# A change to a kernel

A Trainium2 kernel in Tile. Each change is traced through the code before it is run; then its result is given, and at the end why.

## The inputs

From the reference program:

~~~python
D_MODEL = 1024
BATCH = 1
SEQ = 2048
DEPTH = 1
DEC_BATCH = 8
DEC_SEQ = 16
PAST_LEN = 512
CHUNK = 64
Q_BLOCK = 128
N_HEADS_A = 4
HEAD_DIM_A = 64
WIDTH_A = N_HEADS_A * 2 * HEAD_DIM_A
N_HEADS_B = 8
HEAD_DIM_B = 64
WIDTH_B = N_HEADS_B * HEAD_DIM_B
IN_WIDTH = 4 * WIDTH_A + 4 * WIDTH_B + 2 * D_MODEL
ROPE_THETA = 10000.0
NORM_EPS = 1e-6
kernel_name = 'streaming_diff_stickbreak_hybrid'
_drawn_inputs = setup_inputs
def setup_inputs(seed: int = 0) -> dict:
    key = jax.random.key(seed)
    ks = jax.random.split(key, 24)
    f32 = jnp.float32
    nrm = lambda k, shape, s=1.0: (jax.random.normal(k, shape, f32) * s)
    return {
        'x_prompt': nrm(ks[0], (BATCH, SEQ, D_MODEL)),
        'x_sample': nrm(ks[1], (DEC_BATCH, DEC_SEQ, D_MODEL)),
        'c_prompt': nrm(ks[2], (BATCH, D_MODEL)),
        'c_sample': nrm(ks[3], (DEC_BATCH, D_MODEL)),
        'cache_a_k': nrm(ks[4], (DEPTH, DEC_BATCH, PAST_LEN, N_HEADS_A, 2, HEAD_DIM_A)),
        'cache_a_v': nrm(ks[5], (DEPTH, DEC_BATCH, PAST_LEN, N_HEADS_A, 2 * HEAD_DIM_A)),
        'cache_b_k': nrm(ks[6], (DEPTH, DEC_BATCH, PAST_LEN, N_HEADS_B, HEAD_DIM_B)),
        'cache_b_v': nrm(ks[7], (DEPTH, DEC_BATCH, PAST_LEN, N_HEADS_B, HEAD_DIM_B)),
        'norm_g': 1.0 + nrm(ks[8], (DEPTH, D_MODEL), 0.1),
        'w_ada': nrm(ks[9], (DEPTH, D_MODEL, 3 * D_MODEL), 0.5 * D_MODEL ** -0.5),
        'b_ada': nrm(ks[10], (DEPTH, 3 * D_MODEL), 0.02),
        'w_in': nrm(ks[11], (DEPTH, D_MODEL, IN_WIDTH), D_MODEL ** -0.5),
        'lambda_q1': nrm(ks[12], (DEPTH, HEAD_DIM_A), 0.1),
        'lambda_k1': nrm(ks[13], (DEPTH, HEAD_DIM_A), 0.1),
        'lambda_q2': nrm(ks[14], (DEPTH, HEAD_DIM_A), 0.1),
        'lambda_k2': nrm(ks[15], (DEPTH, HEAD_DIM_A), 0.1),
        'subln_g': 1.0 + nrm(ks[16], (DEPTH, 2 * HEAD_DIM_A), 0.1),
        'w_branch_a': nrm(ks[17], (DEPTH, WIDTH_A, D_MODEL), WIDTH_A ** -0.5),
        'w_branch_b': nrm(ks[18], (DEPTH, WIDTH_B, D_MODEL), WIDTH_B ** -0.5),
        'w_out': nrm(ks[19], (DEPTH, D_MODEL, D_MODEL), D_MODEL ** -0.5),
        'final_g': 1.0 + nrm(ks[20], (D_MODEL,), 0.1),
    }
def setup_inputs(seed=0):
    import zlib
    import numpy as np
    out = dict(_drawn_inputs(seed))
    spreads = {}
    factors = {'lambda_q1': 4.805,
     'lambda_q2': 200.0,
     'lambda_k2': 3.5,
     'subln_g': 3.066,
     'cache_b_k': 2.897}
    for name, (base, spread) in spreads.items():
        noise = np.random.default_rng([zlib.crc32(name.encode()), seed]).standard_normal(out[name].shape)
        drawn = base * np.exp(spread * noise) if base else spread * noise
        out[name] = jnp.asarray(drawn.astype(out[name].dtype))
    for name, factor in factors.items():
        out[name] = (out[name] * factor).astype(out[name].dtype)
    return out
~~~

## The kernel

This version passes the check below. Parts that the changes do not touch are left out, as marked.

~~~python
import math
from contextlib import ExitStack
import numpy as np
import concourse.bass as bass
import concourse.tile as tile
from concourse import mybir
from concourse._compat import with_exitstack
F32 = mybir.dt.float32
F16 = mybir.dt.float16
BF16 = mybir.dt.bfloat16
I32 = mybir.dt.int32
AF = mybir.ActivationFunctionType
# ... lines 13 to 15 left out
P = 128
# ... lines 17 to 19 left out
NB = 8
NS = 16
PAST = 512
NT = SEQ // P
# ... lines 24 to 28 left out
SEG = 8
# ... lines 30 to 43 left out
Q_BUFS = 6
# ... lines 45 to 51 left out
C_MA = C_ID + 128
C_MB = C_MA + 64
# ... lines 54 to 57 left out
def shape_constants():
    half = 32
    inv = (10000.0 ** (-np.arange(half, dtype=np.float64) / half)).astype(np.float32)
    pos = np.concatenate([np.arange(SEQ), np.tile(PAST + np.arange(NS), NB)]).astype(np.float32)
# ... lines 62 to 67 left out
    row, col = np.arange(P)[:, None], np.arange(P)[None, :]
    c[: P // 2, C_MA:C_MB] = NEG
    c[:, C_MB:C_MAS] = np.where(col < row, 0.0, NEG)
    c[:, C_MAS:C_MBS] = np.where(col // NS == row // NS, 0.0, NEG)
    c[:, C_MBS:C_SEL] = np.where((col // NS == row // NS) & (col < row), 0.0, NEG)
    c[0, C_SEL : C_SEL + P] = 1.0
    for b in range(NB):
        c[1 + b, C_SEL + P + b * NS : C_SEL + P + (b + 1) * NS] = 1.0
    return c
def interleave(*streams):
    order = []
    for i, pieces in enumerate(streams):
        lo, hi = 0.0, 1.0
        if isinstance(pieces, tuple):
            pieces, lo, hi = pieces
        total = sum(cost for cost, _ in pieces) or 1.0
        done = 0.0
        for j, (cost, fn) in enumerate(pieces):
            order.append((lo + (hi - lo) * (done + cost / 2) / total, i, j, fn))
            done += cost
    for _, _, _, fn in sorted(order, key=lambda e: e[:3]):
        fn()
@with_exitstack
def layer_kernel(ctx: ExitStack, tc: tile.TileContext, a: dict):
    nc = tc.nc
    V, S, G, T = nc.vector, nc.scalar, nc.gpsimd, nc.tensor
    load = nc.sync.dma_start
    last_table = [None]
    def act(**kw):
        i = S.activation(**kw)
        if last_table[0] is not None:
            tc.add_manual_dep(i.ins, last_table[0].ins.name, NOSYNC, reason="table order")
# ... lines 100 to 127 left out
        return x_p[t * P : (t + 1) * P, :] if t < NT else x_s
    def y_rows(t):
        return y_p[t * P : (t + 1) * P, :] if t < NT else y_s
    def out_rows(name, t, lo, n):
        p, s = outs[name]
        return p[t * P : (t + 1) * P, lo : lo + n] if t < NT else s[:, lo : lo + n]
    dram = ctx.enter_context(tc.tile_pool(name="dram", bufs=1, space=bass.MemoryType.DRAM))
    hT_d = [dram.tile([P, w // P, 2, KT, P], F16, name=f"hT_d{g}") for g, (_, w) in enumerate(GROUPS)]
# ... lines 136 to 142 stand in the diff
    tiny = ctx.enter_context(tc.tile_pool(name="tiny", bufs=6))
    unit = ctx.enter_context(tc.tile_pool(name="unit", bufs=2))
    proj = ctx.enter_context(ExitStack())
    c01 = ctx.enter_context(ExitStack())
    wpr = proj.enter_context(tc.tile_pool(name="wpr", bufs=W_BUFS, side="right", reuse_waits="tile"))
    wst = proj.enter_context(tc.tile_pool(name="wst", bufs=2, side="right", reuse_waits="tile"))
    kvp = c01.enter_context(tc.tile_pool(name="kvp", bufs=2))
    stg = c01.enter_context(tc.tile_pool(name="stg", bufs=2))
    BANKS = {"mm": 2, "s": 3, "t": 1, "o": 2}
    def bank(tag, dt=F32):
        return ps.tile([P, 512 if dt == F32 else 1024], dt, tag=tag, name=f"ps_{tag}", bufs=BANKS[tag])
    ident = con.tile([P, P], F32, name="ident")
    load(out=ident, in_=a["shapes"][:, C_ID : C_ID + P])
    sel = con.tile([16, 256], F32, name="sel")
    load(out=sel, in_=a["shapes"][0:16, C_SEL : C_SEL + 256])
    id16 = con.tile([P, P], F16, name="id16")
    V.tensor_copy(out=id16, in_=ident)
    idb = con.tile([P, P], BF16, name="idb")
    V.tensor_copy(out=idb, in_=ident)
    masks = con.tile([P, C_SEL - C_MA], BF16, name="masks")
    mask_a = masks[:, 0:64]
    mask_b = masks[:, C_MB - C_MA : C_MB - C_MA + P]
# ... lines 165 to 170 left out
    def total(col, n=1):
        p = bank("t")
        T.matmul(p[:, 0:n], ones, col, start=True, stop=True)
        return p[:, 0:n]
    def scales(square, pool, name, n=1):
        tag = "sc" if n == 1 else f"sc{n}"
        kw = {} if n == 1 else dict(bufs=1)
        q = tiny.tile([P, n], F32, tag=tag + "_q", name="sc_q", **kw)
        V.tensor_scalar(out=q, in0=square, scalar1=2.0 ** -46, scalar2=None, op0=ALU.max)
        f = tiny.tile([P, n], I32, tag=tag + "_f", name="sc_f", **kw)
        V.tensor_scalar(out=f, in0=q.bitcast(I32), scalar1=24, scalar2=None, op0=ALU.logical_shift_right)
        e = tiny.tile([P, 2 * n], I32, tag=tag + "_e", name="sc_e", **kw)
        V.tensor_scalar(out=e[:, 0:n], in0=f, scalar1=-1.0, scalar2=204.0, op0=ALU.mult, op1=ALU.add)
        V.tensor_scalar(out=e[:, n : 2 * n], in0=f, scalar1=50.0, scalar2=None, op0=ALU.add)
        s = pool.tile([P, 2 * n], I32, tag=name, name=name)
        V.tensor_scalar(out=s, in0=e, scalar1=23, scalar2=None, op0=ALU.logical_shift_left)
        return s.bitcast(F32)
    def rsqrt(sums, n, width, pool, name):
# ... lines 189 to 191 left out
        V.tensor_scalar(out=q, in0=sums, scalar1=1.0 / width, scalar2=EPS, op0=ALU.mult, op1=ALU.add)
        i = tiny.tile([P, m], I32, tag=tag + "_i", name="rs_i", **kw)[:, 0:n]
        V.tensor_scalar(out=i, in0=q.bitcast(I32), scalar1=1, scalar2=None, op0=ALU.logical_shift_right)
        y = pool.tile([P, m], I32, tag=name, name=name)[:, 0:n]
        V.tensor_scalar(out=y, in0=i, scalar1=-1.0, scalar2=1597463007.0, op0=ALU.mult, op1=ALU.add)
        y = y.bitcast(F32)
        t = tiny.tile([P, m], F32, tag=tag + "_t", name="rs_t", **kw)[:, 0:n]
        for _ in range(3):
# ... lines 200 to 204 left out
    def sum_squares(src, n, dst, width=1024):
        for i in range(0, n, width):
            junk = tiny.tile([P, width], F16, tag="junk", name="junk", bufs=1)
            w = min(width, n - i)
            S.activation(out=junk[:, 0:w], in_=src[:, i : i + w], func=AF.Square,
                         accum_out=dst[:, i // width : i // width + 1])
# ... lines 211 to 214 left out
        V.tensor_reduce(out=col, in_=acc[:, 0:n], axis=AX.X, op=ALU.add)
        return col
    def add_up_all(acc):
        col = tiny.tile([P, acc.shape[1]], F32, tag="cols", name="cols", bufs=1)
        V.tensor_reduce(out=col, in_=acc, axis=AX.X, op=ALU.add)
        return col
    def split(hi, lo, src, s, on=None):
        if on is S:
            S.activation(out=hi, in_=src, func=AF.Identity, scale=s)
        elif on is G:
            G.tensor_scalar(out=hi, in0=src, scalar1=s, scalar2=0.0, op0=ALU.mult, op1=ALU.add)
        else:
            V.tensor_scalar(out=hi, in0=src, scalar1=s, scalar2=None, op0=ALU.mult)
        V.scalar_tensor_tensor(out=lo, in0=src, scalar=s, in1=hi, op0=ALU.mult, op1=ALU.subtract)
# ... lines 229 to 236 left out
    def prepare_unit(u, keep=None):
        kept = {}
        h, kind = u // 2, u % 2
        U = dict(h=h, kind=kind, u=u)
        units[u] = U
        def chunk(k):
            if k in kept:
                return kept[k]
            st = wst.tile([P, 2, 4, P], F32, tag="wst", name="wst") if keep is None else keep[:, k // 2, :, :, :]
            for i in range(2):
                load(out=st[:, i, :, :], in_=w_in[:, k + i, :].rearrange("p (j n) -> p j n", n=512)[:, 4 * kind : 4 * kind + 4, h * P : (h + 1) * P])
            st = st.rearrange("p k j n -> p k (j n)")
            if keep is not None:
                kept[k] = st
            return st
        g0, gw = GATES[u]
        gk = 1024 // gw if gw else 0
        def gate_chunk(k):
            st = wst.tile([P, 2, 4, P], F32, tag="wst", name="wst").rearrange("p a j n -> p (a j n)").rearrange("p (k n) -> p k n", k=gk)
            load(out=st, in_=w_in[:, k : k + gk, 4096 + g0 : 4096 + g0 + gw])
            return st
# ... lines 258 to 261 left out
        def gate_cut(k):
# ... lines 263 to 265 left out
            st = gate_chunk(k)
            w = gwp.tile([P, gk, 2, gw], F16, tag="gw", name="gw", bufs=G_BUFS)
            split(w[:, :, 0, :], w[:, :, 1, :], st, U["sg"][:, 0:1], S if k else G)
            U["wg"].append(w)
        def norm(k):
            if k == 0:
                U["acc"] = unit.tile([P, 4], F32, tag="wacc", name="wacc")
            sum_squares(chunk(k).rearrange("p k n -> p (k n)"), 1024, U["acc"][:, k // 2 : k // 2 + 1])
# ... lines 274 to 279 left out
        def cut(k):
            st = chunk(k)
            for i in range(2):
                w = wpr.tile([P, 2, 512], F16, tag="wpair", name="wpair")
                split(w[:, 0, :], w[:, 1, :], st[:, i, :], U["sw"][:, 0:1], S if i % 2 else G)
# ... lines 285 to 289 left out
    def finish_unit(u):
        U = units[u]
        sw, sh = U["sw"], sh_box[0]
        sc = con.tile([P, 7], F32, name=f"usc{u}")
        V.tensor_tensor(out=sc[:, 0:1], in0=U["fsq"], in1=nh2, op=ALU.mult)
        sq = scales(sc[:, 0:1], con, f"sq{u}")
        V.tensor_tensor(out=sc[:, 1:2], in0=sw[:, 1:2], in1=sh[:, 1:2], op=ALU.mult)
        V.tensor_tensor(out=sc[:, 2:3], in0=sc[:, 1:2], in1=sq[:, 0:1], op=ALU.mult)
        V.tensor_scalar(out=sc[:, 3:4], in0=sq[:, 1:2], scalar1=sq[:, 1:2], scalar2=0.125, op0=ALU.mult, op1=ALU.mult)
        V.tensor_scalar(out=sc[:, 4:5], in0=sc[:, 3:4], scalar1=-1.0, scalar2=None, op0=ALU.mult)
        if U["kind"] == 0:
            V.tensor_tensor(out=sc[:, 5:6], in0=sq[:, 1:2], in1=ls[:, 1:2], op=ALU.mult)
        else:
            V.tensor_scalar(out=sc[:, 5:6], in0=sq[:, 1:2], scalar1=2.0 ** -STICK, scalar2=None, op0=ALU.mult)
        if "sg" in U:
            V.tensor_tensor(out=sc[:, 6:7], in0=U["sg"][:, 1:2], in1=sh[:, 1:2], op=ALU.mult)
        U["sc"], U["sq"], U["k"], U["v"] = sc, sq, {}, {}
    wsums = con.tile([P, 16], F32, name="wsums")
# ... lines 308 to 316 stand in the diff
        load(out=ahead[u, t], in_=hT_d[t // 4][:, t % 4, :, :, :])
    def project(U, t):
        kind, h, sc, sq = U["kind"], U["h"], U["sc"], U["sq"]
        g, i = t // 4, t % 4
        box = {}
        def start():
            if t in at_hand:
                box["h"] = at_hand.pop(t)
# ... lines 325 to 328 left out
            box["p"] = bank("mm")
            if kind == 0:
                box["r"] = stg.tile([P, 96], F32, tag="rope", name="rope")
                load(out=box["r"], in_=a["shapes"][:, t * 96 : t * 96 + 96])
        def mm(n):
            hi, wi = ((0, 0), (0, 1), (1, 0))[n % 3]
            k = n // 3
            T.matmul(box["p"], box["h"][:, hi, k, :], U["w"][k][:, wi, :], start=(n == 0), stop=(n == 3 * KT - 1))
        def piece(n):
            if n == 0:
                start()
            for j in range(2 * n, 2 * n + 2):
                mm(j)
            if n == 11:
                finish()
        def finish():
            p, s2, s = box["p"], sc[:, 2:3], sq[:, 0:1]
            pr = stg.tile([P, 512], F32, tag="pr", name="pr", bufs=3)
# ... lines 347 to 361 stand in the diff
                rot = stg.tile([P, 256], F32, tag="rot", name="rot")
                r2 = stg.tile([P, 256], F32, tag="r2", name="r2", bufs=1)
                G.tensor_tensor(out=rot.rearrange("p (c f d) -> p c f d", c=4, f=2), in0=x4,
                                in1=cosT.unsqueeze(1).unsqueeze(1).to_broadcast([P, 4, 2, 32]), op=ALU.mult)
                G.tensor_tensor(out=r2.rearrange("p (c f d) -> p c f d", c=4, f=2), in0=x4[:, :, ::-1, :],
# ... lines 367 to 379 stand in the diff
            load(out=out_rows(nv, t, h * P, P), in_=pr[:, 256:384])
            ui = (h + 4 * kind) * P
# ... lines 382 to 388 stand in the diff
        def gate_piece(n):
            if n == 0:
                box["g"] = bank("t")
            for j in range(per * n, per * n + per):
                hi, wi = ((0, 0), (0, 1), (1, 0))[j % 3]
                k = j // 3
                T.matmul(box["g"][:, 0:gw], box["h"][:, hi, k, :], U["wg"][k // per][:, k % per, wi, :], start=(j == 0), stop=(j == 3 * KT - 1))
            if per * n + per == 3 * KT:
                gt = gwp.tile([P, 512], F32, tag="gt", name="gt", bufs=2)
                S.activation(out=gt[:, 0:gw], in_=box["g"][:, 0:gw], func=AF.Identity, scale=sc[:, 6:7])
                load(out=g_d[t][:, g0 : g0 + gw], in_=gt[:, 0:gw])
        return [lambda n=n: piece(n) for n in range(12)] + [lambda n=n: gate_piece(n) for n in range(3 * KT // per if gw else 0)]
    def transpose_qk(U, t):
# ... lines 402 to 426 stand in the diff
    def buffers(job, seg):
        if "p" not in seg:
            for x in "pn":
                if job["t"] == NT:
                    seg[x] = job["pool"].tile([P, 5 * P], F32, tag="dsc", name="dsc", bufs=4)
                else:
                    seg[x] = scp.tile([P, SEG * P + 4], F32, tag=x, name="sc_" + x, bufs=SC_BUFS)
    def evacuate(job, seg, c, p, lo, n, sc_pos, sc_neg, ch):
        buffers(job, seg)
        if job["U"]["kind"] == 0:
            if "mx" not in job:
                job["mx"] = tiny.tile([P, 2, 4], F32, tag="mx", name="mx")
                job["nch"] = 0
            job["nch"] = max(job["nch"], ch + 1)
            dst = seg[("p", "n")[c]]
            V.tensor_scalar(out=dst[:, lo : lo + n], in0=p[:, 0:n], scalar1=sc_pos, scalar2=None,
                            op0=ALU.mult, op1=ALU.max, accum_out=job["mx"][:, c, ch : ch + 1])
        else:
            act(out=seg["p"][:, lo : lo + n], in_=p[:, 0:n], func=AF.Sigmoid, scale=sc_pos)
            act(out=p[:, 0:n], in_=p[:, 0:n], func=AF.Sigmoid, scale=sc_neg)
    def turn(job, seg, scale=None):
        nb = seg["hi"] - seg["lo"]
        nk = nb * P
        w16 = seg["n"].bitcast(F16)
        hi, lo, src = w16[:, 0:nk], w16[:, nk : 2 * nk], seg["p"][:, 0:nk]
        if scale is None:
            S.copy(out=hi, in_=src)
            V.tensor_tensor(out=lo, in0=src, in1=hi, op=ALU.subtract)
        else:
            split(hi, lo, src, scale, S)
        if job["t"] == NT:
            seg["wt"] = job["pool"].tile([P, 10, P], F16, tag="dwt", name="dwt", bufs=2)
        else:
            seg["wt"] = wtp.tile([P, 2 * SEG, P], F16, tag="wt", name="wt", bufs=WT_BUFS)
        nc.sync.dma_start_transpose(out=seg["wt"][:, 0 : 2 * nb, :], in_=w16[:, 0 : 2 * nk])
    def softmax_pair(job):
        segs = job["segs"]
        nm = tiny.tile([P, 2], F32, tag="nm", name="nm")
        V.tensor_reduce(out=nm, in_=job["mx"][:, :, 0 : job["nch"]], axis=AX.X, op=ALU.max, negate=True)
        l = tiny.tile([P, 2, 2], F32, tag="l", name="l")
        for i, seg in enumerate(segs):
            nk = (seg["hi"] - seg["lo"]) * P
# ... lines 469 to 472 left out
        sums = l[:, :, 0]
        if len(segs) > 1:
            V.tensor_tensor(out=sums, in0=l[:, :, 0], in1=l[:, :, 1], op=ALU.add)
        V.reciprocal(out=r[:, 0:2], in_=sums)
        V.scalar_tensor_tensor(out=r[:, 2:3], in0=sums[:, 0:1], scalar=r[:, 1:2], in1=nlam, op0=ALU.mult, op1=ALU.mult)
        V.tensor_tensor(out=r[:, 0:1], in0=r[:, 0:1], in1=ls[:, 0:1], op=ALU.mult)
        for seg in segs:
            nk = (seg["hi"] - seg["lo"]) * P
# ... lines 481 to 483 left out
    def stick(seg, later, lo, n, src):
        nk = (seg["hi"] - seg["lo"]) * P
        dst = seg["n"]
        if lo + n == nk and later is None:
            first = 2.0 ** STICK
        else:
            first = dst[:, lo + n : lo + n + 1]
            if lo + n == nk:
                V.tensor_copy(out=first, in_=later["n"][:, 0:1])
        V.tensor_tensor_scan(out=dst[:, lo : lo + n][:, ::-1], data0=src[:, 0:n][:, ::-1], data1=zero_t[:, 0:1].to_broadcast([P, n]),
                             initial=first, op0=ALU.mult, op1=ALU.add)
    def stick_weights(job, seg, later):
        m = (seg["hi"] - seg["lo"]) * P - (later is None)
        p, n = seg["p"], seg["n"]
        G.tensor_tensor(out=p[:, 0:m], in0=p[:, 0:m], in1=n[:, 1 : m + 1], op=ALU.mult)
        turn(job, seg)
    def scores(U, t, jobs):
        sc, kind = U["sc"], U["kind"]
# ... lines 502 to 535 stand in the diff
        s = U["sc"][:, 5:6]
        if kind == 0:
            S.activation(out=o, in_=po[:, 0:P], func=AF.Identity, scale=s)
            return o
        ob = pool.tile([P, P], F32, tag="ob", name="ob", bufs=1)
        p4 = po[:, 0 : 2 * P].rearrange("p (c f d) -> p c f d", c=2, f=2)
        oh, ol = (x.rearrange("p (c d) -> p c d", c=2) for x in (ob, o))
        S.activation(out=oh, in_=p4[:, :, 1, :], func=AF.Identity, scale=s)
        V.scalar_tensor_tensor(out=ol, in0=p4[:, :, 0, :], scalar=s, in1=oh, op0=ALU.mult, op1=ALU.add)
        return o
    def store(U, t, o):
        ui = (U["h"] + 4 * U["kind"]) * P
        if U["kind"] == 0:
            sum_squares(o, P, osums[:, t, U["h"] : U["h"] + 1])
        load(out=o_d[t][:, ui : ui + P], in_=o)
    def pv_block(job, seg, po, wj, vt, first, last):
        wt, nb, c = seg["wt"], seg["hi"] - seg["lo"], job["c"]
        if job["U"]["kind"] == 0:
            T.matmul(po[:, 0:P], wt[:, wj, :], vt[:, :, 0, :], start=first, stop=False)
            T.matmul(po[:, 0:P], wt[:, wj, :], vt[:, :, 1, :], start=False, stop=False)
            T.matmul(po[:, 0:P], wt[:, nb + wj, :], vt[:, :, 0, :], start=False, stop=last)
        else:
            T.matmul(po[:, c * P : (c + 1) * P], wt[:, wj, :], vt[:, c, :, :], start=first, stop=False)
            T.matmul(po[:, c * P : c * P + 64], wt[:, nb + wj, :], vt[:, c, 0, :], start=False, stop=last)
    def pv(job):
        U, t, c = job["U"], job["t"], job["c"]
        segs = job["segs"] if U["kind"] == 0 else job["segs"][::-1]
        order = [(seg, j) for seg in segs for j in range(seg["hi"] - seg["lo"])]
        def block(i):
            seg, j = order[i]
            if i == 0 and (U["kind"] == 0 or c == 0):
                U["po", t] = bank("o")
            pv_block(job, seg, U["po", t], j, U["v"][seg["lo"] + j], i == 0, i == len(order) - 1)
            if i == len(order) - 1 and (U["kind"] == 0 or c == 1):
                store(U, t, natural(U, t, U.pop(("po", t))))
        return [(1.5, lambda i=i: block(i)) for i in range(len(order))]
    def cache_column(name, h):
        return ("ak", "av", "bk", "bv").index(name) * 4 + h
    def sample(U, dec, qpad, cs):
        kind, h, t, sc, sq = U["kind"], U["h"], NT, U["sc"], U["sq"]
        nk, nv = ("ak", "av") if kind == 0 else ("bk", "bv")
        heads = 1 if kind == 0 else 2
# ... lines 578 to 612 stand in the diff
                    for f in range(2):
                        for i in range(4):
                            T.matmul(pc[i * 32 : i * 32 + 32, :], qpad[:, f * 2 + c, 2 * i + b, :], box["k", i][:, b * 4 : b * 4 + 4, c, :],
                                     start=(b == 0 and f == 0), stop=(b == 1 and f == 1))
                job = box["jobs"][c % heads]
                seg = job["segs"][0]
                evacuate(job, seg, c, pn[:, c * P : (c + 1) * P], 512, P, sc[:, 3:4], sc[:, 4:5], 1)
                evacuate(job, seg, c, pc, 0, 512, box["f"][:, 0:1], box["f"][:, 1:2], 0)
                if kind == 1:
                    stick(seg, None, 512, P, pn[:, c * P : (c + 1) * P])
                    stick(seg, None, 0, 512, pc)
                    stick_weights(job, seg, None)
            if kind == 0:
                softmax_pair(box["jobs"][0])
        def values(i):
            vc = box.pop((nv, i))
            box["v", i] = v16 = dec.tile([P, 8, 2, P], F16, tag="v16c", name="v16c", bufs=2)
            split(v16[:, :, 0, :], v16[:, :, 1, :], vc, sv, G)
        def output_cached(i):
            if i == 0:
                box["ot"] = dec.tile([P, P], F32, tag="ot", name="ot")
            vs = box.pop(("v", i))
            po = bank("t")
            for b in range(2):
                cols = slice((2 * i + b) * NS, (2 * i + b + 1) * NS)
                for c, job in enumerate(box["jobs"]):
                    r = slice(c * 64, c * 64 + 64) if kind == 1 else slice(0, P)
                    n = 0
                    for vf, wf in ((0, 0), (0, 1), (1, 0)):
                        for j in range(4):
                            T.matmul(po[r, cols], vs[:, b * 4 + j, vf, r], job["segs"][0]["wt"][:, wf * 5 + j, cols], start=(n == 0), stop=(n == 11))
                            n += 1
            c = slice(i * 32, i * 32 + 32)
# ... lines 646 to 652 stand in the diff
            pt = bank("t")
            T.transpose(pt[:, 0:P], box["ot"], ident)
            V.tensor_tensor(out=o, in0=o, in1=pt[:, 0:P], op=ALU.add)
            store(U, t, o)
        def one(fn, *args):
            return (1.0, lambda: fn(*args))
        loads = [(nk, 0), (nk, 1), (nk, 2), (nk, 3), None, (nv, 0), (nv, 1), (nv, 2), (nv, 3)]
        steps = [[] for _ in range(13)]
        steps[4] += [one(queries)]
        steps[6] += [one(scores_all)]
        for i in range(4):
            steps[1 + i] += [one(keys, i)]
            steps[8 + i] += [one(output_cached, i)]
        for i in range(4):
            steps[6 + i] += [one(values, i)]
        for i, x in enumerate(loads):
# ... lines 669 to 673 left out
    def norms():
        srcs = [w[:, k, :] for w in (w_ba, w_bb) for k in range(4)] + [w_out[:, k, :] for k in range(KT)]
        srcs = [(src, wsums[:, i : i + 1]) for i, src in enumerate(srcs)]
        srcs += [(caches[name][:, i * 8 : i * 8 + 8, h * P : (h + 1) * P], csums[:, cache_column(name, h), i : i + 1])
                 for name in caches for h in range(4) for i in range(4)]
        def one(src, dst):
            st = wst.tile([P, 2, 4, P], F32, tag="wst", name="wst").rearrange("p k j n -> p (k j n)")
            load(out=st if len(src.shape) == 2 else st.rearrange("p (j n) -> p j n", n=P), in_=src)
            sum_squares(st, 1024, dst)
        return [lambda src=src, dst=dst: one(src, dst) for src, dst in srcs]
# ... lines 684 to 706 left out
    for m in range(len(steps)):
        starts.append(len(line))
        for i, fn in enumerate(projection(m)):
# ... lines 710 to 714 left out
    at = [0]
# ... lines 716 to 718 left out
    def take(target, need):
        i = at[0]
        out = []
        while i < len(line) and (i < target or any(m <= need for m, _ in line[i : i + 14])):
            out.append((1.0, line[i][1]))
            i += 1
        at[0] = i
# ... lines 726 to 729 left out
    with tc.tile_pool(name="p0", bufs=1) as p0:
        m32 = p0.tile([P, C_SEL - C_MA], F32, name="m32")
        load(out=m32, in_=a["shapes"][:, C_MA:C_SEL])
        V.tensor_copy(out=masks, in_=m32)
        cs = p0.tile([16, D], F32, name="cs")
        load(out=cs[0:1, :], in_=a["c_prompt"])
        load(out=cs[1:9, :], in_=a["c_sample"])
        bg = p0.tile([32, P], F32, name="bg")
        load(out=bg[0:24, :], in_=a["b_ada"][0].rearrange("(j p) -> j p", p=P))
        load(out=bg[24:32, :], in_=a["norm_g"][0].rearrange("(j p) -> j p", p=P))
# ... lines 740 to 744 left out
        def load_x(t0, n):
            xs = []
            for i in range(n):
# ... lines 748 to 750 left out
                load(out=xs[i], in_=x_rows(t0 + i))
            return xs
        pt = bank("t")
        for k in range(KT):
            T.transpose(pt[:, k * 16 : k * 16 + 9], cs[0:9, k * P : (k + 1) * P], ident[0:9, 0:9])
        T.transpose(pt[:, 128:160], bg, ident[0:32, 0:32])
        cT = p0.tile([P, KT, 9], F32, name="cT")
        V.tensor_copy(out=cT, in_=pt[:, 0 : KT * 16].rearrange("p (k r) -> p k r", r=16)[:, :, 0:9])
        bgT = p0.tile([P, 32], F32, name="bgT")
        V.tensor_copy(out=bgT, in_=pt[:, 128:160])
        def modulation(n, p):
            pw = bank("mm")
            for i in range(2):
                wa = wide_tile()
                load(out=wa, in_=w_ada[:, :, n * 512 + i * 256 : n * 512 + (i + 1) * 256])
                for k in range(KT):
                    T.matmul(pw[0:9, i * 256 : (i + 1) * 256], cT[:, k, :], wa[:, k, :], start=(k == 0), stop=(k == KT - 1))
            ms = p0.tile([P, 512], F32, tag="tmp", name="tmp", bufs=2)
            V.tensor_copy(out=ms[0:9, :], in_=pw[0:9, :])
            for j in range(4):
                T.transpose(p[:, j * 16 : j * 16 + 9], ms[0:9, j * P : (j + 1) * P], ident[0:9, 0:9])
        pm = bank("o")
# ... lines 773 to 784 left out
        for i, n in enumerate(("lambda_q1", "lambda_k1", "lambda_q2", "lambda_k2")):
            load(out=lq[:, i, :], in_=a[n][0:1, :].to_broadcast([P, 64]))
        lp = p0.tile([P, 2, 64], F32, name="lp")
        lqv = lq.rearrange("p (a b) d -> p a b d", b=2)
        V.tensor_tensor(out=lp, in0=lqv[:, :, 0, :], in1=lqv[:, :, 1, :], op=ALU.mult)
        le = p0.tile([P, 2], F32, name="le")
        V.tensor_reduce(out=le, in_=lp, axis=AX.X, op=ALU.add)
        act(out=le, in_=le, func=AF.Exp)
        V.tensor_tensor(out=lam, in0=le[:, 0:1], in1=le[:, 1:2], op=ALU.subtract)
        V.tensor_scalar(out=lam, in0=lam, scalar1=LAM_INIT, scalar2=None, op0=ALU.add)
        lb = p0.tile([P, 1], F32, name="lb")
        V.tensor_scalar(out=lb, in0=lam, scalar1=-1.0, scalar2=None, op0=ALU.mult)
        V.tensor_tensor(out=lb, in0=lb, in1=lam, op=ALU.max)
        V.tensor_scalar(out=lb, in0=lb, scalar1=1.0, scalar2=None, op0=ALU.add)
        lf = p0.tile([P, 1], I32, name="lf")
        V.tensor_scalar(out=lf, in0=lb.bitcast(I32), scalar1=23, scalar2=None, op0=ALU.logical_shift_right)
        lx = p0.tile([P, 2], I32, name="lx")
        V.tensor_scalar(out=lx[:, 0:1], in0=lf, scalar1=-1.0, scalar2=268.0, op0=ALU.mult, op1=ALU.add)
        V.tensor_scalar(out=lx[:, 1:2], in0=lf, scalar1=-14.0, scalar2=None, op0=ALU.add)
        V.tensor_scalar(out=ls_i, in0=lx, scalar1=23, scalar2=None, op0=ALU.logical_shift_left)
        V.tensor_scalar(out=nlam, in0=lam, scalar1=-1.0, scalar2=None, op0=ALU.mult)
        load(out=g8, in_=a["subln_g"][0:1, :].to_broadcast([P, P]))
        V.tensor_scalar(out=g8, in0=g8, scalar1=1.0 - LAM_INIT, scalar2=None, op0=ALU.mult)
        pmv = pm[:, 0:256].rearrange("p (j r) -> p j r", r=16)
        b1 = p0.tile([P, 8], F32, name="b1")
        V.tensor_scalar(out=b1, in0=bgT[:, 8:16], scalar1=1.0, scalar2=None, op0=ALU.add)
        def wide(x):
            return x.unsqueeze(2).to_broadcast([P, KT, 9])
        V.tensor_tensor(out=ab[:, 0, :, :], in0=pmv[:, 8:16, 0:9], in1=wide(b1), op=ALU.add)
        V.tensor_tensor(out=ab[:, 0, :, :], in0=ab[:, 0, :, :], in1=wide(bgT[:, 24:32]), op=ALU.mult)
        V.tensor_tensor(out=ab[:, 1, :, :], in0=pmv[:, 0:8, 0:9], in1=wide(bgT[:, 0:8]), op=ALU.add)
        mcol = p0.tile([P, 2], F32, name="mcol")
        V.tensor_reduce(out=mcol[:, 0:1], in_=ab[:, 0, :, :].rearrange("p k r -> p (k r)"), axis=AX.X, op=ALU.max,
                        apply_absolute_value=True)
        jb = p0.tile([P, KT * 9], F32, name="jb")
        S.activation(out=jb, in_=ab[:, 1, :, :].rearrange("p k r -> p (k r)"), func=AF.Square, accum_out=mcol[:, 1:2])
# ... lines 821 to 823 left out
        V.tensor_reduce(out=mx1, in_=pm2[0:1, 0:P], axis=AX.X, op=ALU.max)
        V.tensor_scalar(out=mx1, in0=mx1, scalar1=mx1[:, 0:1], scalar2=2048.0, op0=ALU.mult, op1=ALU.mult)
        V.tensor_scalar(out=mcol[:, 1:2], in0=mcol[:, 1:2], scalar1=2.0, scalar2=None, op0=ALU.mult)
# ... lines 827 to 829 left out
        V.tensor_copy(out=nh2, in_=pm3[:, 0:1])
        sh_box.append(scales(nh2, con, "sh"))
        sh = sh_box[0]
        V.tensor_scalar(out=ab.rearrange("p a k r -> p (a k r)"), in0=ab.rearrange("p a k r -> p (a k r)"),
                        scalar1=sh[:, 0:1], scalar2=None, op0=ALU.mult)
# ... lines 835 to 845 left out
        def modulated(g):
# ... lines 847 to 849 left out
            def piece(k):
# ... lines 851 to 854 left out
                pt = bank("so"[k % 2])
# ... lines 856 to 858 left out
                hi, lo = hp[:, :, 0, k, :], hp[:, :, 1, k, :]
# ... lines 860 to 875 left out
        def gates():
            box = {}
            def last():
# ... lines 879 to 882 left out
                for n in range(2):
                    pt = bank("s")
# ... lines 885 to 914 left out
    def cut(dst, src, k, j, s, n, pool, tag, bufs):
        st = pool.tile([P, 2, 512], F32, tag=tag, name="wst2", bufs=bufs)
        cols = slice(j * 512, (j + 1) * 512)
        load(out=st, in_=src[:, k : k + 2, cols])
        split(dst[:, 0, k : k + 2, cols], dst[:, 1, k : k + 2, cols], st, s[:, 0:1], S if n % 2 else G)
    def transposed(x16, dst, half):
        pt = bank("s", F16)
        for k in range(KT):
            T.transpose(pt[:, k * P : (k + 1) * P], x16[:, half, k * P : (k + 1) * P], id16)
        S.copy(out=dst[:, half * KT : (half + 1) * KT, :], in_=pt.rearrange("p (k n) -> p k n", n=P))
# ... lines 925 to 927 left out
        load(out=o, in_=o_d[t])
        z = inp.tile([P, D], F32, tag="z2", name="z2")
        load(out=z, in_=z_d[t])
# ... lines 931 to 955 left out
        V.tensor_tensor(out=iu, in0=su[:, 1:2], in1=L["s"][0][:, 1:2], op=ALU.mult)
        return dict(u=uT, iu=iu, g=gs)
    tiles = list(range(NT - 1)) + [NT, NT - 1]
    states = {}
    def early_work():
        res = ctx.enter_context(tc.tile_pool(name="resw", bufs=1, side="right", reuse_waits="tile"))
# ... lines 962 to 1003 left out
    with ExitStack() as c2:
        def pool2(name, bufs):
            return c2.enter_context(tc.tile_pool(name=name, bufs=bufs, reuse_waits="tile"))
        dec = pool2("dec", 1)
        res = pool2("res", 1)
        s2 = pool2("s2", 2)
# ... lines 1010 to 1081 left out
        qpad = res.tile([P, 4, NB, 32], F16, name="qpad")
# ... lines 1083 to 1096 left out
        load(out=fg, in_=a["final_g"].rearrange("(o d) -> o d", o=1).to_broadcast([P, D]))
# ... lines 1098 to 1121 left out
    for i, shape in enumerate(_OUTS):
# ... lines 1123 to 1127 left out
~~~

## The check

Each version is built for the chip and then run in the instruction-level simulator with its race detector on. The run must end, and the outputs must be finite and agree with the reference within bounds. A version can fail by a data race, a semaphore race, a deadlock, NaN or inf, wrong values, a read of memory that it has not written, or a refusal by the build. The simulator fills memory that was never written with NaN and refuses most reads of bytes that still belong to an earlier tile. Tile gives a tile its slot at its first write; tiles of one tag take their slots in the order in which the code first writes them, while other ready work may be reordered; a deadlock over slots is found when the kernel is built.

## Change 1, to the kernel above

~~~diff
--- before.py
+++ after.py
@@ -136,7 +136,7 @@
     o_d = [dram.tile([P, D], F32, name=f"o_d{t}") for t in range(NT + 1)]
     z_d = [dram.tile([P, D], F32, name=f"z_d{t}") for t in range(NT + 1)]
     g_d = [dram.tile([P, 2 * D], F32, name=f"g_d{t}") for t in range(NT + 1)]
-    s_d = [dram.tile([P, 8, P], F16, name=f"s_d{u}") for u in range(8)]
+    s_d = [dram.tile([P, 7, P], F16, name=f"s_d{u}") for u in range(8)]
     gate_d = dram.tile([9, D], F32, name="gate_d")
     con = ctx.enter_context(tc.tile_pool(name="con", bufs=1))
     ps = ctx.enter_context(tc.tile_pool(name="ps", bufs=2, space=bass.MemoryType.PSUM))
@@ -308,9 +308,7 @@
     csums = con.tile([P, 16, 4], F32, name="csums")
     osums = con.tile([P, NT + 1, 4], F32, name="osums")
     qs = c01.enter_context(tc.tile_pool(name="qs", bufs=1))
-    qbuf = [qs.tile([P, 2, 2, 2, 64], F16, name=f"qbuf{i}") for i in range(2)]
-    for qb in qbuf:
-        G.memset(qb[:, 1, :, 1, :], 0.0)
+    qbuf = [qs.tile([P, 6, 64], F16, name=f"qbuf{i}") for i in range(2)]
     at_hand, ahead = {}, {}
     def fetch_h(u, t):
         ahead[u, t] = hst.tile([P, 2, KT, P], F16, tag="hg", name="hg")
@@ -347,15 +345,16 @@
             first = P * kind
             S.activation(out=pr[:, first:512], in_=p[:, first:512], func=AF.Identity, scale=sc[:, 1:2])
             qb = qbuf[t % len(qbuf)]
-            k16 = stg.tile([P, 2, 2, 64], F16, tag="k16", name="k16")
+            k16 = stg.tile([P, 4, 64], F16, tag="k16", name="k16")
             vt = kvp.tile([P, 2, 2, 64], F16, tag="v", name="v", bufs=V_BUFS)
-            def halves(dst, src, scale):
-                src = src.rearrange("p (c d) -> p c d", d=64)
-                split(dst[:, :, 0, :], dst[:, :, 1, :], src, scale, S)
+            def keys(src, scale):
+                split(k16[:, 0::3, :], k16[:, 1:3, :], src.rearrange("p (c d) -> p c d", d=64), scale, S)
+            def values(src, scale):
+                split(vt[:, :, 0, :], vt[:, :, 1, :], src.rearrange("p (c d) -> p c d", d=64), scale, S)
             def query(src, scale):
                 src = src.rearrange("p (c d) -> p c d", d=64)
-                S.activation(out=qb[:, 0, :, :, :], in_=src.unsqueeze(2).to_broadcast([P, 2, 2, 64]), func=AF.Identity, scale=scale)
-                V.scalar_tensor_tensor(out=qb[:, 1, :, 0, :], in0=src, scalar=scale, in1=qb[:, 0, :, 0, :], op0=ALU.mult, op1=ALU.subtract)
+                S.activation(out=qb[:, 0:4, :].rearrange("p (c r) d -> p c r d", r=2), in_=src.unsqueeze(2).to_broadcast([P, 2, 2, 64]), func=AF.Identity, scale=scale)
+                V.scalar_tensor_tensor(out=qb[:, 4:6, :], in0=src, scalar=scale, in1=qb[:, 0:4:2, :], op0=ALU.mult, op1=ALU.subtract)
             if kind == 0:
                 cosT, sinT = box["r"][:, 0:32], box["r"][:, 32:96]
                 x4 = pr[:, 0:256].rearrange("p (c f d) -> p c f d", c=4, f=2)
@@ -367,13 +366,13 @@
                                 in1=sinT.rearrange("p (f d) -> p f d", f=2).unsqueeze(1).to_broadcast([P, 4, 2, 32]),
                                 op=ALU.mult)
                 G.tensor_tensor(out=rot, in0=rot, in1=r2, op=ALU.add)
-                halves(vt, p[:, 256:384], s2)
+                values(p[:, 256:384], s2)
                 query(rot[:, 0:128], s)
-                halves(k16, rot[:, 128:256], s)
+                keys(rot[:, 128:256], s)
             else:
                 rot = pr
-                halves(vt, p[:, 256:384], s2)
-                halves(k16, p[:, 128:256], s2)
+                values(p[:, 256:384], s2)
+                keys(p[:, 128:256], s2)
                 query(p[:, 0:128], s2)
             nk, nv = ("ak", "av") if kind == 0 else ("bk", "bv")
             load(out=out_rows(nk, t, h * P, P), in_=rot[:, 128:256])
@@ -382,7 +381,7 @@
             load(out=z_d[t][:, ui : ui + P], in_=pr[:, 384:512])
             U["v"][t] = vt
             if t == NT:
-                load(out=s_d[U["u"]][:, 6:8, :], in_=vt.rearrange("p c f d -> p c (f d)"))
+                load(out=s_d[U["u"]][:, 5:7, :], in_=vt.rearrange("p c f d -> p c (f d)"))
             U["q16", t], U["k16", t] = qb, k16
         g0, gw = GATES[U["u"]]
         per = 1024 // gw if gw else 0
@@ -402,25 +401,31 @@
         g, i = t // 4, t % 4
         q16, k16 = U.pop(("q16", t)), U.pop(("k16", t))
         pt = bank("t", F16)
-        for c in range(2):
-            T.transpose(pt[:, c * P : (c + 1) * P], k16[:, c, :, :].rearrange("p f d -> p (f d)"), id16)
-        for f in range(2):
-            for c in range(2):
-                j = 2 + f * 2 + c
-                T.transpose(pt[:, j * P : (j + 1) * P], q16[:, f, c, :, :].rearrange("p r d -> p (r d)"), id16)
+        for x16, n, lo in ((k16, 2, 0), (q16, 3, 2)):
+            for c in range(n):
+                T.transpose(pt[:, (lo + c) * P : (lo + c + 1) * P], x16[:, 2 * c : 2 * c + 2, :].rearrange("p f d -> p (f d)"), id16)
         if t == NT:
-            sam = stg.tile([P, 6, P], F16, tag="sam", name="sam", bufs=1)
-            qst, kst = sam[:, 0:4, :], sam[:, 4:6, :]
+            sam = stg.tile([P, 5, P], F16, tag="sam", name="sam", bufs=1)
+            qst, kst = sam[:, 0:3, :], sam[:, 3:5, :]
         else:
             if i == 0:
                 U["k"][g] = kvp.tile([P, 2, 512], F16, tag="k", name="k", bufs=K_BUFS)
-            U["q", t] = qst = stg.tile([P, 4, P], F16, tag="qst", name="qst", bufs=Q_BUFS)
+            U["q", t] = qst = stg.tile([P, 3, P], F16, tag="qst", name="qst", bufs=Q_BUFS)
             kst = U["k"][g][:, :, i * P : (i + 1) * P]
         copy = V.tensor_copy if U["kind"] == 1 else S.copy
         copy(out=kst, in_=pt[:, 0:256].rearrange("p (c n) -> p c n", c=2))
-        copy(out=qst, in_=pt[:, 256:768].rearrange("p (j n) -> p j n", j=4))
+        copy(out=qst, in_=pt[:, 256:640].rearrange("p (j n) -> p j n", j=3))
         if t == NT:
-            load(out=s_d[U["u"]][:, 0:6, :], in_=sam)
+            load(out=s_d[U["u"]][:, 0:5, :], in_=sam)
+    def multiply(pc, q, k, mask):
+        for c in range(2):
+            T.matmul(pc[c], q[:, c, :], k[:, c, :], start=True, stop=False)
+            if mask is not None:
+                n = pc[c].shape[1]
+                T.matmul(pc[c][:, n - mask.shape[1] : n], idb, mask, start=False, stop=False)
+        for c in range(2):
+            r = slice(c * 64, c * 64 + 64)
+            T.matmul(pc[c], q[r, 2, :], k[r, c, :], start=False, stop=True)
     def new_job(U, t, c, nb, pool=None):
         segs = [(0, nb)] if t == NT else [(lo, min(lo + SEG, nb)) for lo in range(0, nb, SEG)]
         return dict(U=U, t=t, c=c, pool=pool, segs=[dict(lo=lo, hi=hi) for lo, hi in segs])
@@ -502,34 +507,32 @@
         nch = t // 4 + 1
         own = [new_job(U, t, c, t + 1) for c in range(1 + kind)]
         jobs += own
-        def chunk(c, ch):
-            job = own[c if kind == 1 else 0]
-            seg = job["segs"][ch * 4 // SEG]
+        def chunk(ch):
             n = 512 if ch < t // 4 else (t % 4 + 1) * P
-            p = bank("s")
+            pc = [bank("s") for _ in range(2)]
             qst, kk = U["q", t], U["k"][ch]
             diag = ch == t // 4
-            T.matmul(p[:, 0:n], qst[:, c, :], kk[:, c, 0:n], start=True, stop=False)
-            T.matmul(p[:, 0:n], qst[:, 2 + c, :], kk[:, c, 0:n], start=False, stop=not diag)
-            if diag:
-                m = mask_a if kind == 0 else mask_b
-                T.matmul(p[:, n - m.shape[1] : n], idb, m, start=False, stop=True)
-            evacuate(job, seg, c, p, ch * 512 - seg["lo"] * P, n, sc[:, 3:4], sc[:, 4:5], ch)
+            multiply([p[:, 0:n] for p in pc], qst, kk[:, :, 0:n], None if not diag else mask_a if kind == 0 else mask_b)
+            for c, p in enumerate(pc):
+                job = own[c if kind == 1 else 0]
+                seg = job["segs"][ch * 4 // SEG]
+                evacuate(job, seg, c, p, ch * 512 - seg["lo"] * P, n, sc[:, 3:4], sc[:, 4:5], ch)
             if kind == 0:
-                if diag and c == 1:
+                if diag:
                     softmax_pair(job)
                 return
-            i = job["segs"].index(seg)
-            later = job["segs"][i + 1] if i + 1 < len(job["segs"]) else None
-            stick(seg, later, ch * 512 - seg["lo"] * P, n, p)
-            if ch * 4 == seg["lo"]:
-                if later is not None:
-                    stick_weights(job, later, None)
-                if i == 0:
-                    stick_weights(job, seg, later)
-        order = [(c, ch) for ch in range(nch) for c in range(2)] if kind == 0 else \
-                [(c, ch) for c in range(2) for ch in reversed(range(nch))]
-        return [(2.0 if ch < t // 4 else (t % 4 + 1) / 2, lambda c=c, ch=ch: chunk(c, ch)) for c, ch in order]
+            for c, p in enumerate(pc):
+                job = own[c]
+                seg = job["segs"][ch * 4 // SEG]
+                i = job["segs"].index(seg)
+                later = job["segs"][i + 1] if i + 1 < len(job["segs"]) else None
+                stick(seg, later, ch * 512 - seg["lo"] * P, n, p)
+                if ch * 4 == seg["lo"]:
+                    if later is not None:
+                        stick_weights(job, later, None)
+                    if i == 0:
+                        stick_weights(job, seg, later)
+        return [(4.0 if ch < t // 4 else t % 4 + 1, lambda ch=ch: chunk(ch)) for ch in (range(nch) if kind == 0 else reversed(range(nch)))]
     def natural(U, t, po, pool=stg):
         kind = U["kind"]
         o = pool.tile([P, P], F32, tag="o", name="o")
@@ -578,35 +581,39 @@
         box = {}
         sk, ik, sv, iv = (cs[:, i : i + 1] for n in (nk, nv) for i in (cache_column(n, h), 16 + cache_column(n, h)))
         def fetch():
-            box["s"] = sam = dec.tile([P, 8, P], F16, tag="dsam", name="dsam", bufs=2)
+            box["s"] = sam = dec.tile([P, 7, P], F16, tag="dsam", name="dsam", bufs=2)
             load(out=sam, in_=s_d[U["u"]])
             box["f"] = f = dec.tile([P, 3], F32, tag="dsf", name="dsf", bufs=2)
             V.tensor_scalar(out=f[:, 0:1], in0=ik, scalar1=sq[:, 1:2], scalar2=0.125, op0=ALU.mult, op1=ALU.mult)
             V.tensor_scalar(out=f[:, 1:2], in0=ik, scalar1=sq[:, 1:2], scalar2=-0.125, op0=ALU.mult, op1=ALU.mult)
             V.tensor_scalar(out=f[:, 2:3], in0=iv, scalar1=ls[:, 1:2] if kind == 0 else 2.0 ** -STICK, scalar2=None, op0=ALU.mult)
         def queries():
-            for r in range(2):
-                V.tensor_copy(out=qpad.rearrange("p j (i r) n -> p j i r n", r=2)[:, :, :, r, r * NS : (r + 1) * NS],
-                              in_=box["s"][:, 0:4, :].rearrange("p j (i r s) -> p j i r s", r=2, s=NS)[:, :, :, r, :])
+            def copy(dst, src, rows):
+                for r in range(2):
+                    V.tensor_copy(out=qpad[rows, dst, :, :].rearrange("p (i r) n -> p i r n", r=2)[:, :, r, r * NS : (r + 1) * NS],
+                                  in_=box["s"][rows, src, :].rearrange("p (i r s) -> p i r s", r=2, s=NS)[:, :, r, :])
+            for c in range(2):
+                copy(c, c, slice(0, P))
+                copy(2 + c, 2, slice(c * 64, c * 64 + 64))
         def cache(name, i):
             box[name, i] = kc = dec.tile([P, 8, P], F32, tag="dc", name="dc", bufs=3)
             load(out=kc, in_=caches[name][:, i * 8 : i * 8 + 8, h * P : (h + 1) * P])
         def keys(i):
             kc = box.pop((nk, i))
-            k16 = dec.tile([P, 16, 2, 64], F16, tag="k16c", name="k16c", bufs=2)
-            split(k16[:, :, 0, :], k16[:, :, 1, :], kc.rearrange("p j (c d) -> p (j c) d", c=2), sk, G)
+            k16 = dec.tile([P, 8, 2, 2, 64], F16, tag="k16c", name="k16c", bufs=2)
+            for c in range(2):
+                split(k16[:, :, c, c, :], k16[:, :, c, 1 - c, :], kc[:, :, c * 64 : c * 64 + 64], sk, G)
             box["k", i] = kt = dec.tile([P, 8, 2, P], F16, tag="dks", name="dks", bufs=4)
-            nc.sync.dma_start_transpose(out=kt.rearrange("p j c n -> p (j c) n"), in_=k16.rearrange("p j f d -> p (j f d)"))
+            nc.sync.dma_start_transpose(out=kt.rearrange("p j c n -> p (j c) n"), in_=k16.rearrange("p j c f d -> p (j c f d)"))
         def scores_all():
             box["jobs"] = [new_job(U, t, c, 5, dec) for c in range(heads)]
-            qsam, kn = box["s"][:, 0:4, :], box["s"][:, 4:6, :]
             mask = mask_as if kind == 0 else mask_bs
             pn = bank("s")
             for c in range(2):
-                p = pn[:, c * P : (c + 1) * P]
-                T.matmul(p, qsam[:, c, :], kn[:, c, 0:P], start=True, stop=False)
-                T.matmul(p, qsam[:, 2 + c, :], kn[:, c, 0:P], start=False, stop=False)
-                T.matmul(p, idb, mask, start=False, stop=True)
+                p, r = pn[:, c * P : (c + 1) * P], slice(c * 64, c * 64 + 64)
+                T.matmul(p, box["s"][:, c, :], box["s"][:, 3 + c, :], start=True, stop=False)
+                T.matmul(p, idb, mask, start=False, stop=False)
+                T.matmul(p, box["s"][r, 2, :], box["s"][r, 3 + c, :], start=False, stop=True)
             for c in range(2):
                 pc = bank("s")
                 for b in range(2):
@@ -646,7 +653,7 @@
             S.activation(out=box["ot"][:, c], in_=po[:, c], func=AF.Identity, scale=box["f"][:, 2:3])
         def finish():
             po = bank("s")
-            vn = box["s"][:, 6:8, :].rearrange("p c (f d) -> p c f d", f=2)
+            vn = box["s"][:, 5:7, :].rearrange("p c (f d) -> p c f d", f=2)
             for job in box["jobs"]:
                 pv_block(job, job["segs"][0], po, 4, vn, True, True)
             o = natural(U, t, po, dec)
~~~

### Trace

1. Hunks in order.
- `s_d`: 8 to 7 blocks per unit.
- `qbuf`: now `[P,6,64]`, GpSimd memset removed.
- `k16` becomes `[P,4,64]`; `halves` splits into `keys` and `values`; `query` writes new slots.
- Call sites renamed; the `vt` store goes to `s_d[:,5:7]`.
- `transpose_qk`: 5 transposes into bank "t", `qst` 3 blocks, `sam` 5 blocks; new `multiply`.
- `scores.chunk`: both maps per call, two "s" banks live, 64-row matmuls last.
- `sample`: `dsam` 7 blocks; `queries` writes half the partitions of `qpad` blocks 2 and 3; `k16c` reordered; `scores_all` uses a 64-row matmul; `vn` is blocks 5:7.

2. Key layout. `split(k16[:, 0::3], k16[:, 1:3], ...)` puts hi in slots 0 and 3, lo in slots 1 and 2: hi0, lo0, lo1, hi1. Transposing slots 0:2 gives rows 0-63 hi0, rows 64-127 lo0. Slots 2:4 give rows 0-63 lo1, rows 64-127 hi1. All four slots are written.

3. Query layout. The activation writes slots 0:4 as qh0, qh0, qh1, qh1. The subtract reads `qb[:, 0:4:2]` (qh0, qh1) and writes ql0, ql1 into slots 4:6. Is the removed memset missed here? No: every slot is written. The transposes fill `pt` columns 0-640 of 1024; `kst` reads 0:256 and `qst` 256:640. Block 2 holds ql0 on rows 0-63, ql1 on rows 64-127.

4. `multiply` values. For c=0: qh0·(hi0+lo0), then `q[0:64,2]`·`k[0:64,0]` = ql0·hi0. For c=1: qh1·(lo1+hi1), then `q[64:128,2]`·`k[64:128,1]` = ql1·hi1. These are the old products. Both operands start at the same partition, 0 or 64. Each `pc[c]` is its own tile, so each `start=True` clears only its own bank. The two 64-row matmuls run in different row tiles but write different banks, which closes the collision question between them.

5. Sample indices. `sam` is q 0:3, k 3:5, stored to `s_d[:,0:5]`; v goes to 5:7. All 7 blocks are written and `fetch` loads 7. `scores_all` reads `c`, `3+c`, `2`; `finish` reads 5:7. Consistent. For cached keys, `k16[:,:,c,c]` is hi and `k16[:,:,c,1-c]` lo, giving hi0,lo0 and lo1,hi1, the layout of step 2. The transposing DMA still moves 2048 f16 columns into 16 blocks.

6. `qpad`. The cached matmuls read `qpad[:, f*2+c, 2*i+b, :]` on all 128 partitions. Block 2 now gets rows 0-63 and block 3 rows 64-127. Do the other rows hold zeros? The lines after `qpad = res.tile(...)` are left out. The printed copies, old and new, write only columns `r*NS:(r+1)*NS` of each 32-column entry, while the matmul reads all 32. The passing kernel therefore depends on zeros written outside `queries`, and the columns missing there cover every partition and block. The extent of that fill cannot be read. If it is the whole tile, block 2 is [ql0; 0] against [hi0; lo0] and block 3 is [0; ql1] against [lo1; hi1], both right. The copies keep input and output on the same partitions.

7. `scores_all` in one bank. `pn` holds c=0 in columns 0:128 and c=1 in 128:256. Order on TensorE: full, full, rows 0-63 (stop), then full with `start=True`, full, rows 64-127. The c=0 group ends before the second start clears the bits, and the data stays. Does a different-row-tile write collide? The Trainium skill, "PSUM — Partial Sum Buffer", says different row tiles cannot write one bank at the same time, and measured it for row tiles of one tiling mode. The two 64-row matmuls have two full-array matmuls between them, which use all rows, and "TensorE: Matmul & The Clock Gate" states that matmuls start and end in program order. What remains is a 64-row matmul beside a 128-row one in the same bank, here and in `multiply` on the accumulated columns. These differ in tiling mode and overlap in rows. The Trainium skill does not say that this pair collides, so a small risk stays.

8. "s" slots, kind 0. `BANKS["s"]` is 3; a chunk takes two tiles and evacuates both in the same call. The next chunk takes the third slot and then the first one freed. Those releases rest on VectorE `evacuate` lines written earlier. `job` after the loop is `own[0]` and `softmax_pair` runs on the diagonal chunk, the last. The first-write order of p and n is unchanged. No cycle.

9. Kind 1, score buffers. Before, job 0 finished before job 1 began; now both are live. For t=7 (nb=8, one segment, ch=1,0): job 0 takes one "p" and one "n", job 1 another of each. `buffers` makes both tiles, `evacuate` first writes "p", `stick` first writes "n". For t=15 (segments 0-8, 8-16, ch=3,2,1,0): ch=3 opens A1 and B1, ch=1 opens A0 and B0.
- "p" A1 is last read in `stick_weights(job, later, None)` and its `turn`, at ch=0, since `ch*4 == seg["lo"]` at ch=2 has i=1 and `later` None and does nothing.
- "p" B0 is first written at ch=1, so A1, B1, A0, B0 are live together: 4 slots per tag.
- With fewer than 4, B0's sigmoid at ch=1 needs A1 released. A1's release needs only A1's weights and turn, written later but data-ready, so the scheduler could pull them forward. The turn needs a "wt" slot, and "n" A1 is also read by A0's `stick` copy.
- `SC_BUFS` and `WT_BUFS` are left out. The old kind 0 path at t=15 holds only 2 per tag per job, and old kind 1 also 2 per job, so the printed lines prove only 2 with whatever lookahead the unseen pipeline adds.

10. "wt" order per tile is A1, A0, B1, B0, as before: the second loop at ch=0 runs c=0 then c=1. The four turns now fall in one piece instead of two pairs apart. Their releases come from `pv` of earlier jobs, placed by lines left out; whether those are issued early enough for the slot count cannot be formed.

11. Space shrinks: `qst` 1024 to 768 bytes, `qbuf` 1024 to 768, `sam`, `dsam` smaller. No new tag.

12. Weighing. Layouts, indices and accumulation flags agree in every path. No fault is certain from the printed lines. Possible, in order of meeting: a slot deadlock at build from four live score buffers per tag, a bank conflict for the 64-row matmuls, and unzeroed `qpad` rows. The riskiest new access in view is `box["s"][r, 2, :]` into the shared `pn`, closed by `T.matmul(p, idb, mask, start=False, stop=False)` and the full-row start standing between the two row tiles. The forecast is a pass, with the slot count as the main doubt.

Verdict before the run: it passes the check (chance of passing: 57 in 100).

### Result

The version failed with a data race.

~~~text
PsumBankConflict: PSUM bank conflict (core 0): PE WRITE(ps_s_24106) and the earlier PE WRITE(ps_s_24106) both use PSUM bank 6, partitions 0-31, and nothing orders them: the earlier instruction is PE instruction #24908 and engine PE is only synchronized with PE instructions through #24846. PSUM collision: two Tensor Engine matmuls from different row tiles (stationary operands at SBUF partitions 0 and 64, tiling mode 64x128) write the same PSUM bank quadrant (partitions 0-127 and 0-127) without ordering. The PE array runs different row tiles of one tiling mode concurrently; on trn2 this is NRT error 1004 (PSUM_COLLISION) at 4 or more fp32 columns per matmul and silently wrong sums at 1-2 columns.
Prior Instruction I-24109 :  PE Matmult out=[dt.float32@ps_s_24106_set:[[512, 128], [1, 128]]] in=[dt.float16@dsam_23894_set+384:[[896, 64], [1, 128]], dt.float16@dsam_23894_set+256:[[896, 64], [1, 128]]] start_tensor_calc=False stop_tensor_calc=True tile_size=(64, 128) tile_position=(0, 0) ldweights=False 
Current Instruction I-24112 :  PE Matmult out=[dt.float32@ps_s_24106_set+128:[[512, 128], [1, 128]]] in=[dt.float16@dsam_23894_set+57856:[[896, 64], [1, 128]], dt.float16@dsam_23894_set+57600:[[896, 64], [1, 128]]] start_tensor_calc=False stop_tensor_calc=True tile_size=(64, 128) tile_position=(64, 0) ldweights=False  update:S[PE_49]+=6
~~~

## Trying a fix

The message names two TensorE writes to tile ps_s_24106, bank 6. The earlier, I-24109, has tile position (0, 0) and reads dsam at +256 and +384, blocks 2 and 3: the c=0 `T.matmul(p, box["s"][r, 2, :], ...)` of `scores_all`. The current one, I-24112, has position (64, 0); 57600 is 64·896+256 and 57856 is 64·896+512, so c=1, written to column 128 of the same `pn`. The change made these 64-row products while leaving both maps in one `pn`. Step 7 counted the full-row matmuls between them as ordering, but program order on TensorE is not that: synchronization reaches only #24846. A repair can give each row tile its own bank, as `multiply` does. Moving `pn` into the merged map loop keeps the 64-row products.

~~~diff
--- before.py
+++ after.py
@@ -609,11 +609,10 @@
             box["jobs"] = [new_job(U, t, c, 5, dec) for c in range(heads)]
             mask = mask_as if kind == 0 else mask_bs
-            pn = bank("s")
             for c in range(2):
+                pn = bank("s")
                 p, r = pn[:, c * P : (c + 1) * P], slice(c * 64, c * 64 + 64)
                 T.matmul(p, box["s"][:, c, :], box["s"][:, 3 + c, :], start=True, stop=False)
                 T.matmul(p, idb, mask, start=False, stop=False)
                 T.matmul(p, box["s"][r, 2, :], box["s"][r, 3 + c, :], start=False, stop=True)
-            for c in range(2):
                 pc = bank("s")
                 for b in range(2):
~~~

Each map now writes its new-key scores to its own "s" tile, so rows 0-63 and 64-127 never share a live bank, and a reused bank waits for its evacuation. Four tiles per call pass through three slots: the fourth waits for reads of the first pair, which are written earlier, so no slot cycle appears. The columns read are still the columns written. The unseen zero fill of `qpad` and later values remain the doubts; a pass is likely. Chance of passing: 86 in 100.

The patched version passed the check.

The run confirms that one "s" bank per map removes the reported conflict; the patched version was not run on a chip. It cures the fault: the two row tiles no longer share a live bank, and the 64-row products stay. It gives up slack in tag "s": four tiles now pass through three slots, so the last `pc` waits until the reads of one of map 0's two tiles have ended. By the same reading, taking two "s" tiles before the first loop should serve too; that was not run.

## Why change 1 failed

The deciding rule is in the Trainium skill, "PSUM — Partial Sum Buffer": different row tiles may not write one bank together, software must synchronize them, and disjoint columns do not help. Tile adds nothing beyond queue order between two TensorE accesses to a bank of one tile, such as these two. The original kernel shared `pn` too, but its matmuls there spanned 128 rows, one row tile. Whether the full-array matmuls between prevent overlap on a chip was not run.

The trace in hindsight. Step 7 reached the right pair and closed it wrongly: "The two 64-row matmuls have two full-array matmuls between them, which use all rows". It took program order of start and end as a barrier. The printed loop showed one `bank("s")`, `r` starting at 0 and then 64, and no dependency through another engine between them. Step 4 had closed `multiply` by separate banks, and `pn` fails that same test.

Step 12 repeats the error: the mask matmul closes nothing. The other doubts (four live score buffers in step 9, `qpad` rows in step 6, 64-row beside 128-row matmuls in one bank in step 7) concern accesses that the patched version still makes, and the check reported no fault there. A slot deadlock would have been found when the kernel was built, and `qpad` rows left unwritten would have failed the check as a read of memory that it has not written. For the third doubt, the pass settles nothing about a chip.

To carry over. When a change cuts a matmul's contraction to a partition range such as 0-63 or 64-127, list every such matmul per PSUM tile and check that different row tiles of one tiling mode do not write the same PSUM bank quadrant without a real wait or an explicit drain between them. Other matmuls issued in between do not count as that wait.
